# A change to a kernel

A Trainium2 kernel in Tile. Each change is traced through the code before it is run; then its result is given, and at the end why.

## The inputs

From the reference program:

~~~python
D_MODEL = 1024
BATCH = 1
SEQ = 1024
DEPTH = 1
PLE_DIM = 256
EPS = 1e-6
GMLP_WIDTH = 1024
GMLP_GROUPS = 4
GMLP_GROUP_DIM = GMLP_WIDTH // GMLP_GROUPS
GMLP_CHUNK = 128
HGRN_HEADS = 8
HGRN_KEY_DIM = 128
HGRN_VAL_DIM = 128
HGRN_FORGET_WIDTH = HGRN_HEADS * HGRN_KEY_DIM
HGRN_WIDTH = HGRN_HEADS * HGRN_VAL_DIM
HGRN_CHUNK = 32
COL_SIZES = (GMLP_WIDTH, GMLP_WIDTH, GMLP_WIDTH, HGRN_FORGET_WIDTH, HGRN_FORGET_WIDTH, HGRN_WIDTH, HGRN_WIDTH, D_MODEL, D_MODEL)
IN_COLS = sum(COL_SIZES)
SPLIT_POINTS = tuple(int(c) for c in np.cumsum(COL_SIZES)[:-1])
kernel_name = "hybrid_gmlp_hgrn2_gated_block"
_first_inputs = setup_inputs
_narrow_inputs = setup_inputs
~~~

The reference program's inputs, by name, type and shape:

~~~text
x: float32 [1, 1024, 1024]
p: float32 [1, 1, 1024, 256]
w_in: float32 [1, 1024, 9216]
gmlp_ln_g: float32 [1, 1024]
gmlp_ln_b: float32 [1, 1024]
gmlp_w_s: float32 [1, 4, 128, 128]
gmlp_b_s: float32 [1, 4, 128]
hgrn_lb_logits: float32 [2, 1024]
hgrn_norm_g: float32 [1, 8, 128]
w_branch_a: float32 [1, 1024, 1024]
w_branch_b: float32 [1, 1024, 1024]
w_out: float32 [1, 1024, 1024]
g_pre: float32 [1, 1024]
g_post: float32 [1, 1024]
w_ple: float32 [1, 256, 1024]
w_ple_gate: float32 [1, 1024, 1024]
b_ple_gate: float32 [1, 1024]
g_ple: float32 [1, 1024]
~~~

## The kernel

This version passes the check below. Parts that the changes do not touch are left out, as marked.

~~~python
from contextlib import ExitStack
import concourse.bass as bass
import concourse.tile as tile
from concourse import mybir
from concourse.masks import make_identity
from concourse._compat import with_exitstack
F32 = mybir.dt.float32
F32R = mybir.dt.float32r
I32 = mybir.dt.int32
U8 = mybir.dt.uint8
AF = mybir.ActivationFunctionType
ALU = mybir.AluOpType
AX = mybir.AxisListType
P = 128
T = 1024
D = 1024
NK = D // P
NT = T // P
NH = 8
RAWS = 3
UNITS = 4
QS = 7
KS = 5
WARM = 4
EPS = 1e-6
QSCALE = 128.0 ** -0.5
COL_U, COL_V, COL_ZA, COL_Q, COL_F, COL_I, COL_ZB, COL_AA, COL_AB = range(0, 9 * 1024, 1024)
@with_exitstack
def hybrid_block(
    ctx: ExitStack,
    tc: tile.TileContext,
    x: bass.AP,
    p: bass.AP,
    w_in: bass.AP,
    gmlp_ln_g: bass.AP,
    gmlp_ln_b: bass.AP,
    gmlp_w_s: bass.AP,
    gmlp_b_s: bass.AP,
    hgrn_lb_logits: bass.AP,
    hgrn_norm_g: bass.AP,
    w_branch_a: bass.AP,
    w_branch_b: bass.AP,
    w_out: bass.AP,
    g_pre: bass.AP,
    g_post: bass.AP,
    w_ple: bass.AP,
    w_ple_gate: bass.AP,
    b_ple_gate: bass.AP,
    g_ple: bass.AP,
    out: bass.AP,
):
    nc = tc.nc
    x, p, w_in, out = x[0], p[0, 0], w_in[0], out[0]
    w_branch_a, w_branch_b, w_out = w_branch_a[0], w_branch_b[0], w_out[0]
    w_ple, w_ple_gate, gmlp_w_s = w_ple[0], w_ple_gate[0], gmlp_w_s[0]
    def pool(name, **kw):
        stack = ExitStack()
        return stack, stack.enter_context(tc.tile_pool(name=name, **kw))
    base = ctx.enter_context(tc.tile_pool(name="base", bufs=1))
    dram = ctx.enter_context(tc.tile_pool(name="dram", bufs=1, space=bass.MemoryType.DRAM))
    psd = ctx.enter_context(tc.tile_pool(name="psd", bufs=4, space=bass.MemoryType.PSUM))
    pss = ctx.enter_context(tc.tile_pool(name="pss", bufs=4, space=bass.MemoryType.PSUM))
    wst, wp = pool("wp", bufs=2)
    b_sp = [dram.tile([P, T], F32, name=f"b_sp{j}") for j in range(8)]
    ga_sp = [dram.tile([P, T], F32, name=f"ga_sp{j}") for j in range(8)]
    bf_sp = [dram.tile([P, 2, T], F32, name=f"bf_sp{j}") for j in range(4)]
    v_sp = [dram.tile([P, 8, P], F32, name=f"v_sp{j}") for j in range(8)]
    f_sp = [dram.tile([P, T], F32, name=f"f_sp{j}") for j in range(8)]
    q_sp = [dram.tile([P, T], F32, name=f"q_sp{j}") for j in range(8)]
    u_sp = [dram.tile([P, T], F32, name=f"u_sp{j}") for j in range(8)]
    vn_sp = [dram.tile([P, 8, 256], F32, name=f"vn_sp{j}") for j in range(4)]
    af_sp = {n: dram.tile([P, 4, 512], F32, name=f"af_{n}") for n in ("b11", "b21", "b22", "t1", "t2", "t3", "t4")}
    ma_sp = [dram.tile([P, T], F32, name=f"ma_sp{j}") for j in range(8)]
    wT_sp = dram.tile([P, 4, P], F32, name="wT_sp")
    badd_sp = dram.tile([P, 8, P], F32, name="badd_sp")
    wo_sp = {n: dram.tile([P, 4, 512], F32, name=f"wo_{n}") for n in ("t1", "t2", "t3", "t4")}
    e_sp = [dram.tile([P, 2, D], F32, name=f"e_sp{t}") for t in range(NT // 2)]
    gb_sp = [dram.tile([P, T], F32, name=f"gb_sp{j}") for j in range(8)]
    ident = base.tile([P, P], F32, name="ident")
    cst, cp = pool("consts", bufs=1)
    sst, sp = pool("setup", bufs=1)
    warm = sp.tile([P, 512], F32, name="warm")
    nc.vector.memset(warm, 0.0)
    tiny = base.tile([P, 1], F32, name="tiny")
    nc.vector.memset(tiny, 0.0)
    nc.scalar.activation(out=tiny, in_=tiny, func=AF.Exp)
    rows_g = sp.tile([8, P], F32, name="rows_g")
    nc.sync.dma_start(out=rows_g, in_=g_pre.rearrange("o (k c) -> (o k) c", c=P))
    make_identity(nc, ident)
    def small():
        return pss.tile([P, 512], F32, tag="small", name="small")
    for _ in range(WARM):
        wps = small()
        nc.tensor.matmul(out=wps, lhsT=warm[:, 0:P], rhs=warm, start=True, stop=True)
    def transpose(o, i):
        n = i.shape[0]
        nc.tensor.transpose(out=o, in_=i, identity=ident[:n, :n])
    def rsqrt(pl, v, n, tag):
        y = pl.tile([P, n], F32, tag=f"{tag}y", name=f"{tag}y")
        a = pl.tile([P, n], F32, tag=f"{tag}a", name=f"{tag}a")
        vh = pl.tile([P, n], F32, tag=f"{tag}v", name=f"{tag}v")
        nc.vector.tensor_scalar(out=y.bitcast(I32), in0=v.bitcast(I32), scalar1=-0.5,
                                scalar2=float(0x5F3759DF), op0=ALU.mult, op1=ALU.add)
        nc.vector.tensor_scalar(out=vh, in0=v, scalar1=-0.5, scalar2=None, op0=ALU.mult)
        for _ in range(3):
            if n == 1:
                nc.vector.scalar_tensor_tensor(out=a, in0=y, scalar=y[:, 0:1], in1=vh, op0=ALU.mult, op1=ALU.mult)
            else:
                nc.vector.tensor_tensor(out=a, in0=y, in1=y, op=ALU.mult)
                nc.vector.tensor_tensor(out=a, in0=a, in1=vh, op=ALU.mult)
            nc.vector.scalar_tensor_tensor(out=y, in0=a, scalar=1.5, in1=y, op0=ALU.add, op1=ALU.mult)
        return y
    def rms_scale(pl, ssq, n, width, tag):
        v = pl.tile([P, n], F32, tag=f"{tag}m", name=f"{tag}m")
        nc.vector.tensor_scalar(out=v, in0=ssq, scalar1=1.0 / width, scalar2=EPS, op0=ALU.mult, op1=ALU.add)
        return rsqrt(pl, v, n, tag)
    def split(hi, lo, src):
        nc.scalar.copy(out=hi, in_=src)
        nc.vector.tensor_tensor(out=lo, in0=src, in1=hi.bitcast(F32), op=ALU.subtract)
    def split_dve(hi, lo, src):
        nc.vector.tensor_copy(out=hi, in_=src)
        nc.vector.tensor_tensor(out=lo, in0=src, in1=hi.bitcast(F32), op=ALU.subtract)
    def weight_load(src):
        raw = wp.tile([P, NK, P], F32, tag="raw", name="raw", bufs=RAWS)
        nc.sync.dma_start(out=raw, in_=src.rearrange("(k p) c -> p k c", p=P))
        return raw
    def unit(k):
        return [wp.tile([P, 512], F32R, tag=n, name=n, bufs=UNITS).rearrange("p (k c) -> p k c", k=k)
                for n in ("hi", "lo")]
    def weight_split(raw, splitter):
        parts = []
        for kh in range(2):
            parts.append(unit(4))
            splitter(*parts[-1], raw[:, 4 * kh:4 * kh + 4, :])
        return (lambda k: parts[k // 4][0][:, k % 4, :]), (lambda k: parts[k // 4][1][:, k % 4, :])
    def weights(src):
        return weight_split(weight_load(src), split)
    def accumulate(ps, w, act, parts):
        wh, wl = w
        xh, xl = act
        for k in range(NK):
            steps = [(wh, xl), (wh, xh), (wl, xh)]
            for i, (wt, a) in enumerate(steps):
                for c0, n in parts:
                    nc.tensor.matmul(out=ps[c0 // 512][:, c0 % 512:c0 % 512 + n], lhsT=wt(k), rhs=a(k, c0, n),
                                     start=(k == 0 and i == 0), stop=(k == NK - 1 and i == 2))
    def sum_t1(eng, t1, b11, b12):
        eng.tensor_tensor(out=t1, in0=b12, in1=b11, op=ALU.subtract)
    def sum_t3(eng, t3, b12, b22):
        eng.tensor_tensor(out=t3, in0=b22, in1=b12, op=ALU.subtract)
    def sum_t24(eng, t2, t4, b21, b22, t1):
        eng.tensor_tensor(out=t2, in0=b22, in1=t1, op=ALU.subtract)
        eng.tensor_tensor(out=t4, in0=b21, in1=t2, op=ALU.subtract)
    def big():
        return psd.tile([P, 512], F32, tag="big", name="big")
    def dense_tile():
        return big(), big()
    def wide_load(w, kh, c0, pl=None, tag="raw"):
        raw = (pl or wp).tile([P, 4, 256], F32, tag=tag, name=tag, bufs=RAWS)
        nc.sync.dma_start(out=raw, in_=w[kh * 512:(kh + 1) * 512, c0:c0 + 256].rearrange("(k p) c -> p k c", p=P))
        return raw
    def units_of(a, splitter):
        parts = []
        for k in (0, 2):
            parts.append(unit(2))
            splitter(*parts[-1], a[:, k:k + 2, :])
        return lambda k: tuple(x_[:, k % 2, :] for x_ in parts[k // 2])
    def token_tile(o, lhs, rhs, first, last, **kw):
        (ah, al), (hi, lo) = lhs, rhs
        nc.tensor.matmul(out=o, lhsT=al, rhs=hi, start=first, stop=False, **kw)
        nc.tensor.matmul(out=o, lhsT=ah, rhs=lo, start=False, stop=False, **kw)
        nc.tensor.matmul(out=o, lhsT=ah, rhs=hi, start=False, stop=last, **kw)
    def cols(w, c0, j):
        return w[:, c0 + j * P:c0 + (j + 1) * P]
    xa, xp = pool("xa", bufs=1, side="right")
    def slot(pl, tag, shape, name):
        return [pl.tile(shape, F32R, tag=f"{tag}{n}", name=f"{name}{n}") for n in "hl"]
    xb, xq = pool("xb", bufs=1, side="right")
    blk = {(i, j): slot(xp, f"x{i}{j}", [P, 4, 512], f"h{i}{j}") for i in range(2) for j in range(2)}
    def h_part(n):
        return lambda k, c0, w: blk[k // 4, c0 // 512][n][:, k % 4, c0 % 512:c0 % 512 + w]
    hT = h_part(0), h_part(1)
    col = cp.tile([P, 32], F32, name="col")
    lb = cp.tile([P, NH], F32, name="lb")
    qg = cp.tile([P, NH], F32, name="qg")
    mu_r = cp.tile([P, 8], F32, name="mu_r")
    rv = cp.tile([P, 8], F32, name="rv")
    oml = cp.tile([P, NH], F32, name="oml")
    ones = cp.tile([P, P], F32, name="ones")
    mask0 = cp.tile([P, 8, 16], U8, name="mask0")
    masks = {(H, d): cp.tile([P, 64 * (4 - d)], U8, name=f"mask{H}_{d}") for H in (2, 8) for d in (1, 2, 3)}
    dmask = cp.tile([P, 8, 32], U8, name="dmask")
    pins = xq.tile([P, NT, 256], F32, tag="t1h", name="pins")
    wple = [sp.tile([P, 2, D], F32R, name=f"wple{n}") for n in "hl"]
    p_ready = []
    for tp in range(4):
        nc.sync.dma_start(out=pins[:, 2 * tp:2 * tp + 2, :],
                          in_=p[tp * 256:(tp + 1) * 256, :].rearrange("(t p) c -> p t c", p=P))
        if tp % 3 == 0:
            s = slice(tp // 3 * 512, tp // 3 * 512 + 512)
            raw = wp.tile([P, 2, 512], F32, tag="raw", name="raw", bufs=RAWS)
            nc.sync.dma_start(out=raw, in_=w_ple[:, s].rearrange("(k p) c -> p k c", p=P))
            split(*(a[:, :, s] for a in wple), raw)
        pt = small()
        for t in range(2):
            for k in range(2):
                transpose(pt[:, (2 * t + k) * P:(2 * t + k + 1) * P], pins[:, 2 * tp + t, k * P:(k + 1) * P])
        p_ready.append(unit(4))
        split(*p_ready[-1], pt.rearrange("p (k t) -> p k t", k=4))
    def embedding(h, tp):
        ph, pl = p_ready[tp]
        ev = xq.tile([P, 2, 512], F32, tag=("t2h", "t2l")[tp % 2], name="ev")
        s = slice(h * 512, (h + 1) * 512)
        for t in range(2):
            pe = big()
            for k in range(2):
                for i, (w, a) in enumerate(((wple[0], pl), (wple[1], ph), (wple[0], ph))):
                    nc.tensor.matmul(out=pe, lhsT=a[:, 2 * t + k, :], rhs=w[:, k, s], start=(k == 0 and i == 0),
                                     stop=(k == 1 and i == 2))
            nc.scalar.copy(out=ev[:, t, :], in_=pe)
        nc.sync.dma_start(out=e_sp[tp][:, :, s], in_=ev)
    xts = [sp.tile([P, D], F32, name=f"xt{t}") for t in range(NT)]
    g_col = cp.tile([P, 8], F32, name="g_col")
    pc = small()
    transpose(pc[:, 0:8], rows_g)
    nc.vector.tensor_copy(out=g_col, in_=pc[:, 0:8])
    first = []
    for quarter in range(4):
        ts = (2 * quarter, 2 * quarter + 1)
        for t in ts:
            nc.sync.dma_start(out=xts[t], in_=x[t * P:(t + 1) * P, :])
        for tp in range(2):
            embedding(quarter // 2, 2 * (quarter % 2) + tp)
        if quarter < 2:
            raw = wide_load(w_in, quarter, COL_I)
        ssq = sp.tile([P, 2], F32, name=f"ssq{quarter}")
        for i, t in enumerate(ts):
            sq = sp.tile([P, D], F32, tag="sq", name="sq")
            nc.scalar.activation(out=sq, in_=xts[t], func=AF.Square, accum_out=ssq[:, i:i + 1])
        r = rms_scale(sp, ssq, 2, D, "pre")
        for i, t in enumerate(ts):
            nc.vector.tensor_scalar(out=xts[t], in0=xts[t], scalar1=r[:, i:i + 1], scalar2=None, op0=ALU.mult)
        if quarter < 2:
            first.append(units_of(raw, split))
        q0 = quarter * 256
        for kp in range(NK // 2):
            pt = small()
            for i in range(2):
                for t in ts:
                    transpose(pt[:, i * 256 + (t % 2) * P:i * 256 + (t % 2 + 1) * P], xts[t][:, (2 * kp + i) * P:(2 * kp + i + 1) * P])
            for i in range(2):
                k = 2 * kp + i
                hi, lo = (a(k, q0, 256) for a in hT)
                src = pt[:, i * 256:(i + 1) * 256]
                nc.scalar.activation(out=hi, in_=src, func=AF.Copy, scale=g_col[:, k:k + 1])
                nc.vector.scalar_tensor_tensor(out=lo, in0=src, scalar=g_col[:, k:k + 1], in1=hi.bitcast(F32),
                                               op0=ALU.mult, op1=ALU.subtract)
    sst.close()
    kst, kp = pool("masks", bufs=1, side="right")
    rows = kp.tile([32, P], F32, name="rows")
    nc.sync.dma_start(out=rows[0:16, :], in_=hgrn_lb_logits.rearrange("l (h d) -> (l h) d", d=P))
    nc.sync.dma_start(out=rows[16:24, :], in_=hgrn_norm_g[0])
    nc.sync.dma_start(out=rows[24:32, :], in_=gmlp_ln_g.rearrange("o (j c) -> (o j) c", c=P))
    pc = small()
    transpose(pc[:, 0:32], rows)
    nc.vector.tensor_copy(out=col, in_=pc[:, 0:32])
    mx = kp.tile([P, NH], F32, name="mx")
    e0 = kp.tile([P, NH], F32, name="e0")
    e1 = kp.tile([P, NH], F32, name="e1")
    nc.vector.tensor_tensor(out=mx, in0=col[:, 0:8], in1=col[:, 8:16], op=ALU.max)
    nc.vector.tensor_tensor(out=e0, in0=col[:, 0:8], in1=mx, op=ALU.subtract)
    nc.vector.tensor_tensor(out=e1, in0=col[:, 8:16], in1=mx, op=ALU.subtract)
    nc.scalar.activation(out=e0, in_=e0, func=AF.Exp)
    nc.scalar.activation(out=e1, in_=e1, func=AF.Exp)
    nc.vector.tensor_tensor(out=e1, in0=e1, in1=e0, op=ALU.add)
    nc.vector.reciprocal(out=e1, in_=e1)
    nc.vector.tensor_tensor(out=lb, in0=e0, in1=e1, op=ALU.mult)
    nc.vector.tensor_scalar(out=oml, in0=lb, scalar1=-1.0, scalar2=1.0, op0=ALU.mult, op1=ALU.add)
    norm_g = col[:, 16:24]
    nc.vector.tensor_scalar(out=qg, in0=norm_g, scalar1=QSCALE, scalar2=None, op0=ALU.mult)
    ln_g = col[:, 24:32]
    nc.gpsimd.memset(ones, 1.0)
    def folded(n, w, name):
        return kp.tile([P, 4 * n, w], F32, tag=f"{name}m", name=f"{name}m"), kp.tile([P, n, w], F32, tag=f"{name}f", name=f"{name}f")
    def fold(m, f, dst):
        g = m.rearrange("p (g n) w -> p g n w", g=4)
        nc.gpsimd.tensor_tensor(out=f, in0=g[:, 0], in1=g[:, 1], op=ALU.add)
        for k in (2, 3):
            nc.gpsimd.tensor_tensor(out=f, in0=f, in1=g[:, k], op=ALU.add)
        nc.gpsimd.tensor_copy(out=dst, in_=f.rearrange("p n w -> p (n w)").unsqueeze(1).broadcast_to([P, 8, f.shape[1] * f.shape[2]]))
    m, f = folded(16, 1, "sub")
    nc.gpsimd.memset(m, 1.0)
    nc.gpsimd.affine_select(out=m, in_=m, pattern=[[-2, 64], [0, 1]], compare_op=ALU.is_equal,
                            fill=0.0, base=0, channel_multiplier=1)
    fold(m, f, mask0)
    eye = kp.tile([P, 32], F32, name="eye")
    nc.gpsimd.tensor_tensor(out=eye, in0=ident[:, 0:32], in1=ident[:, 32:64], op=ALU.add)
    for k in (2, 3):
        nc.gpsimd.tensor_tensor(out=eye, in0=eye, in1=ident[:, 32 * k:32 * k + 32], op=ALU.add)
    nc.gpsimd.tensor_copy(out=dmask, in_=eye.unsqueeze(1).broadcast_to([P, 8, 32]))
    for H in (2, 8):
        ns = 32 // H
        for d in (1, 2, 3):
            m, f = folded(ns // 4, (4 - d) * H, f"q{d}")
            mv = m.rearrange("p b (j h) -> p b j h", h=H)
            nc.gpsimd.memset(m, 1.0)
            nc.gpsimd.affine_select(out=mv, in_=mv, pattern=[[-4 * H, ns], [-H, 4 - d], [0, H]],
                                    compare_op=ALU.is_ge, fill=0.0, base=0, channel_multiplier=1)
            nc.gpsimd.affine_select(out=mv, in_=mv, pattern=[[4 * H, ns], [H, 4 - d], [0, H]],
                                    compare_op=ALU.is_ge, fill=0.0, base=H - 1, channel_multiplier=-1)
            fold(m, f, masks[H, d].rearrange("p (c x) -> p c x", c=8))
    kst.close()
    def run(steps):
        for _ in steps:
            pass
    def hT_tile(k, t):
        return tuple(a(k, t * P, P) for a in hT)
    tst, tk = pool("tokens", bufs=1)
    stats = tk.tile([P, 8, 4, 6], F32, name="stats")
    def token_room():
        return tk.tile([P, 512], F32, tag="tq", name="tq", bufs=9)
    def to_heads(c0, g, r):
        h = c0 // P
        v = r.rearrange("p (t c) -> p t c", t=2)
        for i in range(2):
            nc.gpsimd.dma_start(out=v_sp[h + i][:, 2 * g:2 * g + 2, :], in_=v[:, :, i * P:(i + 1) * P])
    def to_norm(c0, g, r):
        j = c0 // 256
        v = r.rearrange("p (t c) -> p t c", t=2)
        for t in range(2):
            nc.vector.bn_stats(out=stats[:, 2 * g + t, j, :], in_=v[:, t, :])
        nc.gpsimd.dma_start(out=vn_sp[j][:, 2 * g:2 * g + 2, :], in_=v)
    def values(c0, g, ps):
        r = token_room()
        nc.scalar.copy(out=r, in_=ps)
        to_heads(c0, g, r)
    def token_first():
        for g in range(4):
            ps = big()
            for k in range(NK):
                for t in range(2):
                    token_tile(ps.rearrange("p (t c) -> p t c", t=2)[:, t, :], hT_tile(k, 2 * g + t), first[k // 4](k % 4),
                               k == 0 and t == 0, k == NK - 1 and t == 1)
            values(0, g, ps)
    def token_plain(w0, c0, sink):
        ps = [big() for _ in range(4)]
        for kh in range(2):
            w = units_of(wide_load(w_in, kh, w0 + c0), split)
            last = kh == 1
            for k, t in ([(k, t) for g in range(2) for k in range(4) for t in range(4 * g, 4 * g + 4)] if last else
                         [(k, t) for k in range(4) for t in range(NT)]):
                token_tile(ps[t // 2].rearrange("p (t c) -> p t c", t=2)[:, t % 2, :], hT_tile(4 * kh + k, t), w(k),
                           kh == 0 and k == 0 and t % 2 == 0, last and k == 3 and t % 2 == 1)
        for g in range(4):
            sink(c0, g, ps[g])
    def token_pair(w0, c0, b, sink):
        a = {}
        for i in range(2):
            for kh in range(2):
                a[kh, i] = wide_load(w_in, kh, w0 + c0 + 256 * i, *((wp, "raw"), (tk, "rawx"))[kh])
        def room(tag):
            return tk.tile([P, 4, 256], F32, tag=tag, name=tag)
        def combine(x_, y, op, o):
            nc.vector.tensor_tensor(out=o, in0=x_, in1=y, op=op)
            return o
        def prod(banks, wt, blk_, onto=False):
            w = units_of(wt, split)
            for g in range(2):
                for k in range(4):
                    for t in range(2):
                        tok = slice((2 * g + t) * P, (2 * g + t + 1) * P)
                        token_tile(banks[g].rearrange("p (t c) -> p t c", t=2)[:, t, :],
                                   tuple(x_[:, k, tok] for x_ in blk_), w(k), k == 0 and t == 0 and not onto,
                                   k == 3 and t == 1, skip_group_check=onto)
        def keep(banks):
            r = []
            for x_ in banks:
                r.append(token_room())
                nc.scalar.copy(out=r[-1], in_=x_)
            return r
        def result(i, half, banks, kept, own=False):
            for g in range(2):
                o = token_room() if own else kept[g]
                nc.vector.tensor_tensor(out=o, in0=banks[g], in1=kept[g], op=ALU.add)
                sink(c0 + 256 * i, 2 * half + g, o)
        chain, last = [big(), big()], [big(), big()]
        b5, b4 = [small(), small()], [small(), small()]
        prod(chain, a[0, 0], b["b11"])
        p1 = keep(chain)
        s1 = combine(a[0, 1], a[1, 1], ALU.add, room("S"))
        prod(last, a[1, 0], b["b21"])
        result(0, 0, last, p1)
        s2 = combine(s1, a[0, 0], ALU.subtract, room("S2"))
        prod(chain, s2, b["t2"], True)
        u2 = keep(chain)
        prod(b5, s1, b["t1"])
        s3 = combine(a[0, 0], a[0, 1], ALU.subtract, s1)
        prod(chain, s3, b["t3"], True)
        u3 = keep(chain)
        s4 = combine(a[1, 0], s2, ALU.subtract, s2)
        prod(b4, a[1, 1], b["t4"])
        result(1, 1, b5, u3, True)
        prod(b5, s4, b["b22"], True)
        result(1, 0, b4, u3)
        result(0, 1, b5, u2)
    t_blk = [slot(xq, f"t{i}", [P, 4, 512], f"t{i}") for i in range(3)]
    sust, su = pool("sums", bufs=1)
    def join_tile(tag="q", bufs=4):
        return su.tile([P, 512], F32, tag=tag, name=tag, bufs=bufs)
    t4 = []
    def join(b, k):
        o = join_tile()
        nc.vector.tensor_tensor(out=o, in0=b[0][:, k, :].bitcast(F32), in1=b[1][:, k, :].bitcast(F32), op=ALU.add)
        return o
    def sums(k):
        b12, t1 = join(blk[0, 1], k), join(blk[0, 0], k)
        nc.vector.tensor_tensor(out=t1, in0=b12, in1=t1, op=ALU.subtract)
        split(t_blk[0][0][:, k, :], t_blk[0][1][:, k, :], t1)
        t2 = join(blk[1, 1], k)
        nc.vector.tensor_tensor(out=b12, in0=t2, in1=b12, op=ALU.subtract)
        split(t_blk[2][0][:, k, :], t_blk[2][1][:, k, :], b12)
        nc.vector.tensor_tensor(out=t2, in0=t2, in1=t1, op=ALU.subtract)
        split(t_blk[1][0][:, k, :], t_blk[1][1][:, k, :], t2)
        t4.append(join_tile("t4", 4))
        b21 = join(blk[1, 0], k)
        nc.vector.tensor_tensor(out=t4[k], in0=b21, in1=t2, op=ALU.subtract)
    token_first()
    sums(0)
    sums(1)
    token_plain(COL_I, 256, values)
    sums(2)
    sums(3)
    t4_blk = slot(xp, "x01", [P, 4, 512], "t3")
    for k in range(4):
# ... lines 435 to 440 left out
    for k in range(4):
        top, low, t12, t34 = (wk.tile([P, 2, 512], F32, tag=n, name=n) for n in ("top", "low", "t12", "t34"))
# ... lines 443 to 449 left out
    def gelu_norm(c0, g, r):
        nc.scalar.activation(out=r, in_=r, func=AF.Gelu)
        to_norm(c0, g, r)
# ... lines 453 to 455 left out
    wT = kp.tile([P, 4, P], F32, name="wT")
    badd = kp.tile([P, 8, P], F32, name="badd")
    ws = kp.tile([P, 4, P], F32, name="ws")
# ... lines 459 to 466 left out
    lnb = kp.tile([1, D], F32, name="lnb")
    bs = kp.tile([1, 512], F32, name="bs")
    rs = kp.tile([1, 512], F32, name="rs")
# ... lines 470 to 487 left out
    mv = tk.tile([P, 8, 2], F32, name="mv")
    var = tk.tile([P, 8], F32, name="var")
# ... lines 490 to 496 left out
    def quarter_tile():
        return pp.tile([P, 512], F32, tag="q", name="q", bufs=QS)
    gst, gp = pool("hgrn", bufs=1)
    sc = gp.tile([P, 8, P], F32, name="sc")
    near = gp.tile([P, 8, 32], F32, name="near")
# ... lines 502 to 504 left out
    def load_head(h):
        r = []
        for tag, src in (("F", f_sp[h]), ("Q", q_sp[h])):
            r.append(gp.tile([P, T], F32, tag=tag, name=tag))
            nc.sync.dma_start(out=r[-1], in_=src)
        return r
    def head(h):
        F, Q = load_head(h)
        K = gp.tile([P, T], F32, tag="K", name="K")
        Qp = gp.tile([P, T], F32, tag="Qp", name="Qp")
# ... lines 515 to 518 left out
        early = gp.tile([P, 8, P], F32, tag="st", name="early").rearrange("p c d -> p (c d)")
# ... lines 520 to 532 left out
        def pair_level(l, G):
            H = 1 << l
# ... lines 535 to 555 left out
            Gn = gp.tile([P, n], F32, tag=f"G{l}", name=f"G{l}") if l else early[:, 512:1024]
# ... lines 557 to 559 left out
        def quad_level(H, G, then=None):
# ... lines 561 to 564 left out
            X = gp.tile([P, n, 6, H], F32, tag="X", name="X")
            W = gp.tile([P, n, 2], F32, tag="W", name="W")
            Gn = gp.tile([P, n], F32, tag=f"Gq{H}", name=f"Gq{H}")
            def g(j, w=1):
                return gv[:, :, j:j + w].broadcast_to([P, n, H]) if w == 1 else \
                    gv[:, :, j:j + w].unsqueeze(3).broadcast_to([P, n, w, H])
# ... lines 571 to 604 left out
        G = yield from pair_level(0, F)
        V = gp.tile([P, 8, P], F32, tag="F", name="V")
        nc.sync.dma_start(out=V, in_=v_sp[h])
        def near_in():
            for b in range(4):
                rows = slice(32 * b, 32 * b + 32)
                nc.scalar.copy(out=sc[rows, :, 32 * b:32 * b + 32], in_=near[rows])
        G = yield from quad_level(2, G)
        G = yield from quad_level(8, G, near_in)
        G = yield from pair_level(5, G)
        G = yield from pair_level(6, G)
        Kt = gp.tile([P, 8, P], F32, tag="Q", name="Kt")
# ... lines 617 to 623 left out
        st = gp.tile([P, 8, P], F32, tag="st", name="st")
# ... lines 625 to 634 left out
        oN = gp.tile([P, 8, P], F32, tag="X", name="oN")
        ossq = gp.tile([P, 8], F32, tag="ossq", name="ossq")
# ... lines 637 to 657 left out
        def finish():
            z = gp.tile([P, T], F32, tag="st", name="z")
            for g in range(2):
                nc.scalar.activation(out=z[:, g * 512:(g + 1) * 512], in_=pt[g], func=AF.Copy, scale=qg[:, h:h + 1])
            nc.gpsimd.dma_start(out=b_sp[h], in_=z)
        pending.append(finish)
    def row_halves(w):
        return w.rearrange("(two k p) c -> two p k c", two=2, p=P)
    def row_parity(w):
        return w.rearrange("(k two p) c -> two p k c", two=2, p=P)
    def product(o, a, b, onto=False):
        wh, wl = unit(4)
        split(wh, wl, a)
        for k in range(4):
            for i, (w, x_) in enumerate(((wh, b[1]), (wh, b[0]), (wl, b[0]))):
                nc.tensor.matmul(out=o, lhsT=w[:, k, :], rhs=x_[:, k, :], start=(k == 0 and i == 0 and not onto),
                                 stop=(k == 3 and i == 2), skip_group_check=onto)
    def combine(x_, y, op, o):
        nc.vector.tensor_tensor(out=o, in0=x_, in1=y, op=op)
        return o
    def pair(a11, a21, a12, a22, b, post, out=None, mid=None, bank=big, pl=None):
        chain, b4, b5, last = (bank() for _ in range(4))
        pl = pl or pp
        def sum_tile(tag):
            return pl.tile([P, 4, P], F32, tag=tag, name=tag, bufs=1)
        def kept_tile():
            return pl.tile([P, 512], F32, tag="k", name="k", bufs=KS)
        def keep(src):
            o = kept_tile()
            nc.scalar.copy(out=o, in_=src)
            return o
        def result(i, half, x_, y, room):
            o = out(i, half) if out else room
            nc.vector.tensor_tensor(out=o, in0=x_, in1=y, op=ALU.add)
            post(i, half, o, o)
# ... lines 693 to 728 left out
    def weight_pair(w, c0, b, post, **kw):
        yield from weight_product(pair_load(w, c0), b, post, **kw)
    def pair_load(w, c0, pl=None):
        return [half_load(half, c0, pl) for half in w]
    def half_load(half, c0, pl=None):
        r = (pl.tile([P, 4, 256], F32, tag="raw2", name="raw2", bufs=4) if pl else
             wp.tile([P, 4, 256], F32, tag="raw", name="raw", bufs=RAWS))
        nc.sync.dma_start(out=r, in_=half[:, :, c0:c0 + 256])
        return r
    def loads_of_two(w, c0):
        r = [], []
        for half in w:
            for i in range(2):
                r[i].append(half_load(half, c0 + 256 * i, dp))
            yield r
    def weight_product(r, b, post, **kw):
        return pair(r[0][:, :, 0:P], r[0][:, :, P:2 * P], r[1][:, :, 0:P], r[1][:, :, P:2 * P], b, post, **kw)
    def both(one, two):
        for _ in zip(one, two):
            pass
        run(one)
        run(two)
    def at(tag):
        return (xp if tag[0] == "x" else xq), tag
    def fill(tag, src, shape, name):
        b = slot(*at(tag), shape, name)
        n = shape[1] // 2
        for k in (0, n):
            raw = wp.tile([P, n, shape[2]], F32, tag="raw", name="raw", bufs=RAWS)
            nc.sync.dma_start(out=raw, in_=src[:, k:k + n, :])
            split(*(a[:, k:k + n, :] for a in b), raw)
        return b
# ... lines 761 to 763 left out
    def reload(src, half):
        o = quarter_tile()
        nc.sync.dma_start(out=o, in_=src[:, half * 512:(half + 1) * 512])
        return o
    def stored(dst, half, q):
        nc.gpsimd.dma_start(out=dst[:, half * 512:(half + 1) * 512], in_=q)
    def projection(kind, jp, r=None, **kw):
        def forget(i, half, q, src):
            h = 2 * jp + i
            nc.scalar.activation(out=q, in_=src, func=AF.Sigmoid)
            nc.scalar.activation(out=q, in_=q, func=AF.Identity, scale=oml[:, h:h + 1], bias=lb[:, h:h + 1])
            stored(f_sp[h], half, q)
        def query(i, half, q, src):
            nc.scalar.activation(out=q, in_=src, func=AF.Silu)
            stored(q_sp[2 * jp + i], half, q)
        def gate_of(dst):
            def post(i, half, q, src):
                nc.scalar.activation(out=q, in_=src, func=AF.Sigmoid)
                stored(dst[2 * jp + i], half, q)
            return post
        def unit_u(i, half, q, src):
            nc.scalar.activation(out=q, in_=src, func=AF.Gelu)
            stored(u_sp[2 * jp + i], half, q)
        def mix_b(i, half, q, src):
            nc.scalar.activation(out=q, in_=src, func=AF.Silu)
            nc.vector.tensor_tensor(out=q, in0=q, in1=reload(b_sp[2 * jp + i], half), op=ALU.mult)
            nc.gpsimd.dma_start(out=bf_sp[jp][:, i, half * 512:(half + 1) * 512], in_=q)
        ya = {}
        def spill(n, t):
            nc.gpsimd.dma_start(out=af_sp[n][:, jp, :], in_=t)
# ... lines 794 to 823 left out
        if kind == "ZA":
            wT_j, badd_j = (pp.tile(shape, F32, tag=n, name=n) for n, shape in (("wTj", [P, P]), ("baddj", [P, 2, P])))
# ... lines 826 to 831 left out
    def all_heads():
        for h in range(NH):
            yield from head(h)
        while pending:
            pending.pop()()
        yield
# ... lines 838 to 855 left out
    def branch_a(jp, r, **kw):
        def post(i, half, q, src):
            j = 2 * jp + i
            nc.vector.tensor_tensor(out=q, in0=src, in1=reload(ga_sp[j], half), op=ALU.mult)
            stored(ma_sp[j], half, q)
        return weight_product(r, a_blocks, post, **kw)
# ... lines 862 to 866 left out
    mt = [mp.tile([P, 2, 8, 256], F32, name=f"merged{i}") for i in range(2)]
    def merged(j, half):
        return mt[half][:, :, j, :]
    def pairs_of(a):
        return a.rearrange("p (q t) -> p q t", q=2)
    first = weight_load(cols(w_branch_b, 0, 0))
    B = [fill(tag, bf_sp[k], [P, 2, T], f"B{k}") for k, tag in enumerate(("x00", "x01", "t1", "t0"))]
    wo = row_halves(w_out)
    o_blocks = {}
    def B_part(n):
        return lambda k, c0, w: B[k // 2][n][:, k % 2, c0:c0 + w]
    for j in range(8):
        py = dense_tile()
# ... lines 880 to 891 left out
    def rest_of_blocks():
        for n, tag, src in (("t1", "x00", wo_sp["t1"]), ("t3", "x01", wo_sp["t3"]),
                            ("b21", "t1", wo[1][:, :, 0:512]), ("b22", "t0", wo[1][:, :, 512:1024])):
            o_blocks[n] = fill(tag, src, [P, 4, 512], f"wo_{n}")
# ... lines 896 to 898 left out
    def sum_squares(src, tag):
        s2 = op.tile([P, 2], F32, tag=f"{tag}2", name=f"{tag}2", bufs=2)
        ssq = op.tile([P, 1], F32, tag=f"{tag}1", name=f"{tag}1", bufs=2)
        for h in range(2):
            sq = quarter_tile()
            nc.scalar.activation(out=sq, in_=src[:, h * 512:(h + 1) * 512], func=AF.Square, accum_out=s2[:, h:h + 1])
        nc.vector.tensor_tensor(out=ssq, in0=s2[:, 0:1], in1=s2[:, 1:2], op=ALU.add)
        return ssq
    def x1_norm(t):
        xt = [reload(x[t * P:(t + 1) * P, :], half) for half in range(2)]
        r = rms_scale(op, sum_squares(x1[t], "po"), 1, D, "post")
        for half in range(2):
            s = x1[t][:, half * 512:(half + 1) * 512]
            nc.vector.scalar_tensor_tensor(out=s, in0=s, scalar=r[:, 0:1], in1=gpo[half], op0=ALU.mult, op1=ALU.mult)
            nc.vector.tensor_tensor(out=s, in0=s, in1=xt[half], op=ALU.add)
    def x1T(t):
        tag = ("x01h", "x01l", "t1h", "t1l")[t % 4]
        parts = at(tag)[0].tile([P, 2, 8, P], F32R, tag=tag, name="x1T")
        for g in range(2):
            pt = small()
            for i in range(4):
                k = 4 * g + i
                transpose(pt[:, i * P:(i + 1) * P], x1[t][:, k * P:(k + 1) * P])
            split(*(parts[:, n, 4 * g:4 * g + 4, :] for n in range(2)), pt.rearrange("p (k t) -> p k t", k=4))
        return parts
    for tp in range(4):
        m = mt[tp // 2][:, tp % 2, :, :]
        run(pair(m[:, 0:4, 0:P], m[:, 0:4, P:2 * P], m[:, 4:8, 0:P], m[:, 4:8, P:2 * P], o_blocks,
                 lambda i, half, q, src: None,
                 lambda i, half: x1[2 * tp + i][:, half * 512:(half + 1) * 512],
                 None if tp else rest_of_blocks))
        if tp == 3:
            wg = []
            for k, tag in enumerate(("t2", "x10", "x11", "x00")):
                wg.append(fill(tag, w_ple_gate[2 * k * P:(2 * k + 2) * P, :].rearrange("(k p) c -> p k c", p=P),
                               [P, 2, D], f"wg{k}"))
                if k == 0:
                    xT = [x1T(0)]
        if tp:
            for i in range(2):
                x1_norm(2 * tp - 2 + i)
    gpl, bbc = ([pp.tile([P, 512], F32, tag="k", name="k", bufs=KS) for _ in range(2)] for _ in range(2))
    for h in range(2):
# ... lines 942 to 944 left out
    def gate(parts, t, pieces):
        ps = dense_tile() if len(pieces) == 2 else None
        out = []
        for c0, n in pieces:
            o = ps[c0 // 512] if ps is not None else small()[:, 0:n]
            for k in range(NK):
                wh, wl = (a[:, k % 2, c0:c0 + n] for a in wg[k // 2])
                nc.tensor.matmul(out=o, lhsT=parts[:, 1, k, :], rhs=wh, start=(k == 0), stop=False)
                nc.tensor.matmul(out=o, lhsT=parts[:, 0, k, :], rhs=wl, start=False, stop=False)
                nc.tensor.matmul(out=o, lhsT=parts[:, 0, k, :], rhs=wh, start=False, stop=(k == NK - 1))
            out.append(o)
        return out
    xT.append(x1T(1))
    for t in range(NT):
# ... lines 959 to 964 left out
        e, gt = (wp.tile([P, D], F32, tag="raw", name="gt", bufs=RAWS) for _ in range(2))
        nc.sync.dma_start(out=e, in_=e_sp[t // 2][:, t % 2, :])
        s2 = op.tile([P, 3], F32, tag="pl2", name="pl2", bufs=2)
        ssq = op.tile([P, 1], F32, tag="pl1", name="pl1", bufs=2)
# ... lines 969 to 990 left out
_INS = ['x', 'p', 'w_in', 'gmlp_ln_g', 'gmlp_ln_b', 'gmlp_w_s', 'gmlp_b_s', 'hgrn_lb_logits', 'hgrn_norm_g',
        'w_branch_a', 'w_branch_b', 'w_out', 'g_pre', 'g_post', 'w_ple', 'w_ple_gate', 'b_ple_gate', 'g_ple']
_OUTS = [((1, 1024, 1024), 'float32')]
def kernel(**inputs):
# ... lines 995 to 1001 left out
    for name in _INS:
        a = _np.ascontiguousarray(inputs[name])
        arrays[f"in_{name}_dram"] = a
        args.append(nc.dram_tensor(f"in_{name}_dram", a.shape, _mybir.dt.from_np(a.dtype), kind="ExternalInput").ap())
    for i, (shape, dtype) in enumerate(_OUTS):
        dt = _mybir.dt.from_np(_np.dtype(dtype))
        args.append(nc.dram_tensor(f"out_{i}_dram", shape, dt, kind="ExternalOutput").ap())
# ... lines 1009 to 1013 left out
~~~

## The check

Each version is built for the chip and then run in the instruction-level simulator with its race detector on. The run must end, and the outputs must be finite and agree with the reference within bounds. A version can fail by a data race, a semaphore race, a deadlock, NaN or inf, wrong values, a read of memory that it has not written, or a refusal by the build. The simulator fills memory that was never written with NaN and refuses most reads of bytes that still belong to an earlier tile. Tile gives a tile its slot at its first write; tiles of one tag take their slots in the order in which the code first writes them, while other ready work may be reordered; a deadlock over slots is found when the kernel is built.

## Change 1, to the kernel above

~~~diff
--- before.py
+++ after.py
@@ -21,7 +21,7 @@
 UNITS = 4
 QS = 7
 KS = 5
-WARM = 4
+WARM = 3
 EPS = 1e-6
 QSCALE = 128.0 ** -0.5
 COL_U, COL_V, COL_ZA, COL_Q, COL_F, COL_I, COL_ZB, COL_AA, COL_AB = range(0, 9 * 1024, 1024)
@@ -201,6 +201,7 @@
             raw = wp.tile([P, 2, 512], F32, tag="raw", name="raw", bufs=RAWS)
             nc.sync.dma_start(out=raw, in_=w_ple[:, s].rearrange("(k p) c -> p k c", p=P))
             split(*(a[:, :, s] for a in wple), raw)
+    def prepare(tp):
         pt = small()
         for t in range(2):
             for k in range(2):
@@ -230,7 +231,12 @@
         for t in ts:
             nc.sync.dma_start(out=xts[t], in_=x[t * P:(t + 1) * P, :])
         for tp in range(2):
+            if not quarter:
+                prepare(tp)
             embedding(quarter // 2, 2 * (quarter % 2) + tp)
+        if not quarter:
+            prepare(2)
+            prepare(3)
         if quarter < 2:
             raw = wide_load(w_in, quarter, COL_I)
         ssq = sp.tile([P, 2], F32, name=f"ssq{quarter}")
~~~

### Trace

1. The hunks in order.
 - Hunk 1: `WARM` 4 to 3. This drops one warm matmul and one `small()` tile (pool `pss`, tag "small", 4 slots).
 - Hunk 2: the transposes, `p_ready.append(unit(4))` and the split leave the load loop and become the body of `prepare(tp)`. They touch `pins` (tag "t1h"), tag "small", and tags "hi"/"lo" (`UNITS` = 4).
 - Hunk 3: in quarter 0, `prepare(0)`, embedding(0,0), `prepare(1)`, embedding(0,1), then `prepare(2)` and `prepare(3)`.

2. Do the scope and names still hold? `def prepare` stands after the load loop at the level of that loop. Its locals are `pt`, `t` and `k`. `p_ready` is appended to, never rebound, so the closure reaches the outer list. `ident` is set through `make_identity(nc, ident)` earlier. The later `pt` and `raw` are assigned in the quarter loop before use. Nothing is unbound.

3. Is each index of `p_ready` filled before it is read? Quarter 0 calls `embedding(0, 0)` after `prepare(0)` (list length 1) and `embedding(0, 1)` after `prepare(1)` (length 2). Quarter 1 reads entries 2 and 3, and the list has length 4 by then. Quarter 2 reads 0 and 1 with h=1; quarter 3 reads 2 and 3. Appends happen in order 0,1,2,3, so entry tp holds token pair tp.

4. Who writes the source bytes? All four DMAs into `pins[:, 2 * tp:2 * tp + 2, :]` remain in the load loop, covering t = 0..7. `prepare(3)` reads t = 6 and 7, written by the trip tp=3. The weight loads remain too: tp=0 fills `wple` columns 0:512 and tp=3 fills 512:1024. Embedding with h=0 needs the first half, h=1 the second. Both exist ahead of every reader.

5. Does `pins` lose its slot before `prepare(3)`? Pool `xq` has bufs=1, and tag "t1h" is next claimed by `t_blk = [slot(xq, f"t{i}", ...)]`, much later. The `ev` tiles use "t2h" and "t2l", which are other tags. No overlap arises from running prepares after the first `ev`.

6. Can "hi"/"lo" close a slot cycle? The first writes now run p0, p1, p2, p3, then the quarter 0 units f0 and f1, then the quarter 1 units f2 and f3. The four p units take the four slots with no wait. f0 needs p0 released, and p0's last reader is embedding(1,0) in quarter 2. That matmul needs `wple`, p0, a "big" bank and then an `ev` slot; none depends on f0. f1 follows p1 the same way, and f2 and f3 follow p2 and p3, last read in quarter 3. The quarter transposes and `hT` writes do not read `first` either; `token_first` reads it after the loop. A cycle would need an f unit written ahead of p2 or p3. `prepare(2)` and `prepare(3)` precede `first.append(units_of(raw, split))`, so that order does not occur.

7. Does tag "raw" (`RAWS` = 3) shift? Its order is still two `w_ple` pieces, then wide loads for quarters 0 and 1. The fourth load waits only for the first `w_ple` piece's split, which claims no "hi" slot. This closes without a cycle.

8. Tag "small" by hand: the three warm tiles take three slots, the g_col tile `pc` takes the fourth, then the p `pt` tiles reuse slots as they free. Warm tiles are never read and free after their matmul; `pc` frees after its copy to `g_col`. Each `pt` frees after `split` has read it. `pc` writes columns 0:8 by transposing the `[8, P]` tile `rows_g`, and exactly 0:8 are read. A p `pt` writes four 128-column blocks, (2t+k) = 0..3, all 512 columns, before it is read whole. No unwritten PSUM is read.

9. Does any bank rely on the fourth warm matmul for its written-bits? The Trainium skill's PSUM page says a first matmul with the clearing flag overwrites. The embedding chain opens with `start=(k == 0 and i == 0)` in its own "big" bank. "small" tiles here receive transposes, which accumulate nothing, and `prod(b5, s1, ...)` starts its bank before the `onto` product. The warm results feed nothing.

10. Engine legality: the moved instructions have the same operands, fp32 transpose to PSUM, ScalarE copy and VectorE subtract to SBUF with one PSUM input. ScalarE and VectorE both read `pt`; tile dependencies cover the shared bank. Space is unchanged, since no tile grows. The ranges left out in `kernel`, `pair` and others are not affected by these names.

11. No fault was found. The riskiest access is the "hi"/"lo" claim by `prepare(3)` placed after embeddings began; it is closed by its position ahead of `first.append(units_of(raw, split))`. Forecast: the version passes, with the same arithmetic in a different issue order.

Verdict before the run: it passes the check (chance of passing: 95 in 100).

### Result

The version passed the check. It also gave the right result on a Trainium2 chip.

## Why change 1 passed

A near version deadlocked:

~~~text
DeadlockException: Deadlock detected!
Tile hi_370 (needed by I-372, InstTensorCopy from kernel.py::118) is waiting for a slot of tag 'hi' (without tag= or offset=, a tile's tag is its name) of pool 'wp' (bufs=4); all of that tag's slots are held by hi_245, hi_272, hi_319, hi_323.
Tile raw_1319 (needed by I-1320, InstDMACopy from kernel.py::160) is waiting for a slot of tag 'raw' (without tag= or offset=, a tile's tag is its name) of pool 'wp' (bufs=3); all of that tag's slots are held by raw_1042, raw_1148, raw_419.
If the tiles on a line above must be live at the same time, raise bufs= for their tag or give some of them another tag.
  line 1012, in kernel: with _tile.TileContext(nc) as tc:
~~~

From that version to this one:

~~~diff
--- before.py
+++ after.py
@@ -232,7 +232,10 @@
             nc.sync.dma_start(out=xts[t], in_=x[t * P:(t + 1) * P, :])
         for tp in range(2):
-            if quarter < 2:
-                prepare(2 * quarter + tp)
+            if not quarter:
+                prepare(tp)
             embedding(quarter // 2, 2 * (quarter % 2) + tp)
+        if not quarter:
+            prepare(2)
+            prepare(3)
         if quarter < 2:
             raw = wide_load(w_in, quarter, COL_I)
~~~

The easiest place to break was tag "hi" (4 slots) of pool `wp`. A prepared pair is released only after its h=1 embedding, and the `first` units are held until `token_first`.

In the near version `prepare(2 * quarter + tp)` gave the order p0, p1, f0, f1, p2, p3. The message fits: hi_370, likely p2, waits while hi_245, hi_272, hi_319 and hi_323, likely p0, p1, f0 and f1, hold every slot. p0 would be freed by `embedding(1, 0)` in quarter 2. Its "big" and `ev` tiles come after those of `embedding(0, 2)`, which reads p2. f0 and f1 are freed later still. The cycle closes. The stuck "raw" tile is likely a consequence, since later splits cannot run.

Here `prepare(2)` and `prepare(3)` stand before `first.append(units_of(raw, split))`, so the order is p0, p1, p2, p3, f0 to f3. No prepare waits for a "hi" or "lo" slot. f0 waits for `embedding(1, 0)`, which needs only p0, `wple` and earlier embeddings whose inputs exist.

The deciding rule, first writes of a tag in code order against slots held to the last read, comes from the stated check and the code. The message shows the full tag.

The trace in hindsight. Step 6 decided it: it lists the four p units first, has f0 wait for `embedding(1,0)`, and says "A cycle would need an f unit written ahead of p2 or p3", which is exactly the near version's order. It names the "big" and `ev` needs but does not spell out that their order behind `embedding(0, 2)` would close that cycle. The recounts hold: four prepared units, two units per `units_of` call, four "raw" loads in this part, eight columns of `pc`. The result settles the doubts on slot order and on dropping one warm matmul, in the simulator and on the chip. Only the last sentence of step 10 speaks of left-out lines, and the printed code cannot confirm it; the slot argument does not rest on it.

To carry over. When tile writes are moved between loop trips, list the tag's first writes in the new code order with each tile's last reader, and check that no long-held tile takes the tag's last free slot ahead of one that an earlier tile's release depends on, also through the order of other tags.
